# A change to a kernel

A Trainium2 kernel in raw Bass. Each change is traced through the code before it is run; then its result is given, and at the end why.

## The inputs

From the reference program:

~~~python
D_MODEL = 2048
BATCH = 1
SEQ = 256
DEPTH = 1
N_MIXERS = 2
HEAD_DIM = 128
GDN_QK_HEADS = D_MODEL // HEAD_DIM
GDN_V_HEADS = 2 * GDN_QK_HEADS
GDN_CONV = 4
GDN_CHUNK = 64
GDN_DQK = GDN_QK_HEADS * HEAD_DIM
GDN_DV = GDN_V_HEADS * HEAD_DIM
GDN_CONV_CH = 2 * GDN_DQK + GDN_DV
GDN_IN = GDN_CONV_CH + GDN_DV + 2 * GDN_V_HEADS
NSA_Q_HEADS = D_MODEL // HEAD_DIM
NSA_KV_HEADS = NSA_Q_HEADS // 4
NSA_GROUP = NSA_Q_HEADS // NSA_KV_HEADS
N_BRANCH = 3
CMP_LEN = 32
CMP_STRIDE = 16
SLC_LEN = 64
SLC_TOP = 16
WINDOW = 512
NSA_QBLOCK = 64
NSA_DQ = NSA_Q_HEADS * HEAD_DIM
NSA_DKV = NSA_KV_HEADS * HEAD_DIM
NSA_IN = NSA_DQ + 6 * NSA_DKV + NSA_Q_HEADS * N_BRANCH
_FF_RAW = -(-8 * D_MODEL // 3)
D_FF = -(-_FF_RAW // 256) * 256
ROPE_THETA = 10000.0
POS_OFFSET_MAX = 32768
LN_EPS = 1e-5
NORM_EPS = 1e-6
ALPHA_DN = (2 * DEPTH) ** 0.25
BETA_DN = (8 * DEPTH) ** -0.25
CHUNK = 64
CONV_WIDTH = D_MODEL
CONV_K = 3
SSM_WIDTH = D_MODEL // 2
SSM_GROUP = 16
SSM_STATE = 64
def setup_inputs(seed=0):
    out = dict(first_inputs(seed))
    for name, value in second_inputs(seed + 1).items():
        if name != "x":
            out[name + "_2"] = value
    return out
def setup_inputs(seed=0):
    import zlib
    import numpy as np
    out = dict(_drawn_inputs(seed))
    spreads = {}
    factors = {'mod_b': 4.884,
     'ln_b': 3.617,
     'gdn_norm_w': 3.353,
     'norm_g_2': 5.887,
     'a_re_2': 64.0,
     'a_im_2': 64.0,
     'log_dt_2': 64.0,
     'b_re_2': 64.0,
     'b_im_2': 64.0,
     'c_re_2': 64.0,
     'c_im_2': 64.0,
     'b_glu_2': 200.0,
     'final_g_2': 22.039,
     'd_skip_2': 4.817,
     'w_glu_2': 7.005,
     'w_out_b_2': 4.262}
    for name, (base, spread) in spreads.items():
        noise = np.random.default_rng([zlib.crc32(name.encode()), seed]).standard_normal(out[name].shape)
        drawn = base * np.exp(spread * noise) if base else spread * noise
        out[name] = __import__('jax').numpy.asarray(drawn.astype(out[name].dtype))
    for name, factor in factors.items():
        out[name] = (out[name] * factor).astype(out[name].dtype)
    return out
~~~

## The kernel

This version passes the check below. Parts that the changes do not touch are left out, as marked.

~~~python
import math
from contextlib import ExitStack
import concourse.bass as bass
import concourse.mybir as mybir
F32 = mybir.dt.float32
F32R = mybir.dt.float32r
ALU = mybir.AluOpType
ACT = mybir.ActivationFunctionType
P = 128
T = 256
TT = T // P
D = 2048
KD = D // P
NH = 32
NQK = 16
NIT = NQK // 2
VH = 4
# ... lines 18 to 24 left out
LEVELS = (2, 4, 8, 16, 32)
BIG = -1.0e30
V_MODB, V_C, V_FG = 0, 96, 112
V_LNG, V_LNB, V_NG, V_CW2 = 128, 160, 192, 208
V_CW = 256
V_NW, V_BGLU, V_DSK = 512, 513, 521
# ... lines 31 to 50 stand in the diff
CK_HYB = CK_FD + 8
CK_MIX = CK_HYB + 32
# ... lines 53 to 69 left out
C_V, C_BG, C_CG, C_ZA, C_U, C_ZB, C_GA, C_GB = 0, 2048, 4096, 6144, 8192, 9216, 10240, 12288
MAGIC = 12582912.0
# ... lines 72 to 78 stand in the diff
MOD_SEQ = [c + 4 * i for c in range(4) for i in range(2)]
def build(nc, A, out):
    ctx = ExitStack()
    with ctx:
        def sb(name, shape, dt=F32):
            return ctx.enter_context(nc.sbuf_tensor(name, shape, dt))
        def sem(name):
            return ctx.enter_context(nc.semaphore(name))
        ident = sb("ident", [P, P])
        ones = sb("ones", [P, P])
        mneg = sb("mneg", [P, P])
# ... lines 90 to 92 left out
        identc = masks[:, 5, 0:64]
        pick2 = masks[0:2 * NH, 5, 64:64 + NH]
        vc = sb("vc", [P, 640])
        modt = sb("modt", [P, 96])
# ... lines 97 to 108 left out
        at = [0]
# ... lines 110 to 119 left out
        oT = take(NH, T)
# ... lines 121 to 123 left out
        acc = take(2, 512)
        mod_at = [at[0] + 2048 * i for i in range(3)]
        pend = take(8, T)
        zpend = take(VH, T)
        qk = take(4, T)
        vT = take(VH, T)
        zt = take(8, P)
        Xb = take(8, P)
        tb_at = at[0]
        Tb = take(8, P)
        Xc = Xb.rearrange("p a b -> p (a b)")[:, 0:512].rearrange("p (n t) -> p n t", t=64)
        Ub = take(8, P)
        Tc, Uc = (Tb.rearrange("p a b -> p (a b)")[:, 512 * i:512 * (i + 1)].rearrange("p (n t) -> p n t", t=64)
                  for i in range(2))
        sqb = Xb.rearrange("p a b -> p (a b)")
        rnb = Tb.rearrange("p a b -> p (a b)")
        db_at = at[0]
        dTb = take(8, P)
        lTb = take(8, P)
        mod_at.append(at[0])
        aTb = take(8, P)
        vtok = take(8, P)
        kg_at = at[0]
        kg0 = take(VH, P)
        vn0 = take(VH, P)
        vn1, rhs1, ob, oz = kg0, vn0, dTb, lTb
        Sb = take(VH, P)
        rowm = take(VH, P)
        msum = take(8)
        take(VH * P - 8)
        tk = take(7, NH)
        tkc = take(7, VH)
        cwc = take(4, 8)
        ssq = take(8)
        rstd = take(8)
        sel = rstd[:, 0:1]
        bT = take(T)
        aT = take(T)
        wba = arena[:, kg_at:kg_at + 1024]
        wm = [arena[:, o:o + 2048].rearrange("p (k n) -> p k n", n=512) for o in mod_at] + mw
        gx = take(4, T)
        cstage = gx[0:KD, 0, 0:P]
        alog = take(4)
# ... lines 167 to 178 left out
        o_s = [over("oh", x_at, NH, T), over("ol", arena_at, NH, T)]
        h_s = [over("hh", h_at, KD, T), over("hl", x_at, KD, T)]
        res = arena[:, A1:B1].rearrange("p (t n) -> p t n", t=TT)
        at[0] = 0
# ... lines 183 to 191 left out
        at[0] = B2
# ... lines 193 to 212 left out
        at[0] = -(-at[0] // 8) * 8
# ... lines 214 to 222 left out
        at[0] = 0
# ... lines 224 to 229 left out
        at[0] = B1
# ... lines 231 to 253 left out
        at[0] = 0
# ... lines 255 to 257 left out
        at[0] = gb_at
# ... lines 259 to 261 left out
        def slot(n):
            return 4 * (n % 2) + n // 2
        def compact(bank):
            return bank[:].rearrange("p (a c) -> p a c", a=2)[:, :, 0:256].rearrange("p a (m t) -> p a m t", t=64)
        def four(x):
            return x.rearrange("p (a m) t -> p a m t", a=2)
        def by_n(x):
            return x.rearrange("p a m t -> p m a t")
        def heads(x):
            return x.rearrange("p (m a) t -> p m a t", a=2)
        def fl(x):
            return x.rearrange("p a b -> p (a b)")
# ... lines 274 to 276 left out
        pd = [ctx.enter_context(nc.psum_tensor(f"pd{i}", [P, 1024], F32)) for i in range(2)]
# ... lines 278 to 294 left out
        s_h1, s_h2, s_h3 = sem("s_h1"), sem("s_h2"), sem("s_h3")
        s_wb1, s_wb2 = sem("s_wb1"), sem("s_wb2")
# ... lines 297 to 302 stand in the diff
        s_pe = sem("s_pe")
        s_v = sem("s_v")
        s_a = sem("s_a")
        s_g = sem("s_g")
        s_cst = sem("s_cst")
        s_p0 = sem("s_p0")
        s_a0 = sem("s_a0")
        s_v0 = sem("s_v0")
# ... lines 311 to 329 left out
        s_oh = sem("s_oh")
        s_os = sem("s_os")
        s_osv = sem("s_osv")
# ... lines 333 to 369 left out
            def link(ins):
                n[0] += 1
                ins.then_inc(own, 1)
                eng.wait_ge(own, n[0])
# ... lines 374 to 390 left out
            def mod_load(t):
                if t >= 6:
                    sp.wait_ge(s_md, t - 5)
                k, ch = 4 * (t % 4), MOD_SEQ[t // 4]
                sp.dma_start(wm[t % 6], mod_w[:, k:k + 4, ch * 512:(ch + 1) * 512]).then_inc(s_mod[t % 6], 16)
# ... lines 396 to 493 left out
        def _(pool):
            link, restart = chain(pool, s_gg)
            def mod_load(base, t):
                pool.wait_ge(s_acc, base + (t - 1))
                k = t % 4
                pool.dma_start(mw[t % 2], mod_w[:, 4 * k:4 * k + 4, bass.ds(base * 128 + (t // 4) * 512, 512)])\
                    .then_inc(s_mw[t % 2], 16)
# ... lines 501 to 507 left out
            with nc.allow_non_contiguous_dma("gate weights"):
                pool.dma_start(wba.rearrange("p (k n) -> p k n", k=KD), w_in[:, :, GB:GB + 64]).then_inc(s_wba, 16)
                pool.dma_start(alog[0:NH, 0:1], A["gdn_a_log"].rearrange("a h -> h a")).then_inc(s_wba, 16)
                pool.dma_start(alog[0:NH, 1:2], A["gdn_dt_bias"].rearrange("a h -> h a")).then_inc(s_wba, 16)
            nc.gpsimd.memset(ones[:], 1.0).then_inc(s_cst, 1)
# ... lines 513 to 528 left out
            def batch(it, o_low=None):
                restart()
                rows = gcT[0:2 * NH, 0:P].unsqueeze(1).broadcast_to([2 * NH, VH, P])
                pick = pick2[:, bass.ds(it * VH, VH)].unsqueeze(2).broadcast_to([2 * NH, VH, P])
                nc.gpsimd.tensor_tensor(rowm[0:2 * NH], rows, pick, ALU.mult).then_inc(s_g, 1)
                if o_low:
                    o_low(1)
                for t in range(2):
                    mod_load(it * 8 + 32, t)
                for t in range(1, 22):
# ... lines 539 to 547 stand in the diff
                        low(it + 2, t)
            def o_low(i):
                pool.wait_ge(s_oh, i + 1)
                k = slice(4 * i, 4 * i + 4)
                flat4 = lambda x: x.rearrange("p a b -> p (a b)")
                nc.gpsimd.tensor_tensor(flat4(o_s[1][:, k, :]), flat4(oT[:, k, :]), flat4(o_s[0][:, k, :]).bitcast(F32),
                                        ALU.subtract).then_inc(s_os, 1)
            gcT = gx[:, 3, :]
            pool.wait_ge(s_low, 4 + 21)
            for t in range(21, NCH):
                low(0, t)
# ... lines 559 to 565 stand in the diff
            restart()
            pool.wait_ge(s_v, NIT * len(VO))
# ... lines 568 to 628 left out
        def _(pe):
            def tr(dst, src):
                n = src.shape[0]
                return nc.tensor.transpose(dst, src, ident[0:n, 0:n])
# ... lines 633 to 712 left out
            def ochunk(c):
                if c == 0:
                    pe.wait_ge(s_zo, NIT)
                if c == 12:
                    pe.wait_ge(s_cd, NIT * 2)
                pe.wait_ge(s_low, NIT * NCH + (c + 5))
                g, kp = c // 12, c % 12
                if c == 0:
                    pe.wait_ge(s_osv, 1)
                elif 2 <= c < 12:
                    pe.wait_ge(s_os, kp // 2)
                for h in range(TT):
                    for k in range(2):
                        for i, (x, w) in enumerate(((0, wh), (0, wl), (1, wh))):
                            m = nc.tensor.matmul(halves(pg[g])[:, h, :], o_s[x][:, 2 * kp + k, h * P:(h + 1) * P],
                                                 w[c % RING][:, k, :], skip_group_check=True,
                                                 start=(kp == 0 and k == 0 and i == 0), stop=False)
                m.then_inc(s_pk, 1)
# ... lines 731 to 741 left out
            for c in range(4):
                pe.wait_ge(s_h3, c + 1)
                m = gate_sums(c)
                if c == 3:
                    m.then_inc(s_p0, 1)
# ... lines 747 to 762 left out
                gchunk(0, 6 * c + 3)
                if c < 2:
# ... lines 765 to 775 stand in the diff
                gchunk(0, 6 * c + 5)
                if c < 2:
# ... lines 778 to 783 stand in the diff
                bp, bv, ba, bg = it * len(PEO), it * len(VO), it * len(AO), it * len(GO)
                def V(name): pe.wait_ge(s_v, bv + VO[name])
# ... lines 786 to 826 stand in the diff
                    return bank[64 * half:64 * half + 64, col:col + 64]
                def crossed(s, b, n):
                    return (b, slot(n)) if s == 2 else (n % 2, 4 * b + n // 2)
# ... lines 830 to 832 left out
                def flip_blocks(bank, src, at):
                    for n in range(8):
                        for b in range(2):
                            r = slice(64 * b, 64 * b + 64)
# ... lines 837 to 845 stand in the diff
                            m = nc.tensor.matmul(block(pd[par], n % 2, n // 2), lTb[0:64, n, 64:P], Tc[0:64, n, :],
                                                 start=True, stop=True)
                    else:
                        for b, n in each_block():
                            r = slice(64 * b, 64 * b + 64)
                            m = nc.tensor.matmul(block(pd[par], *crossed(s, b, n)), lTb[r, n, r], Tc[r, n, :],
# ... lines 852 to 864 stand in the diff
                        r = slice(64 * half, 64 * half + 64)
                        m = nc.tensor.matmul(block(pd[par], b, slot(n)), Uc[r, i, :], Xc[r, i, :], start=True, stop=True)
                    m.then_inc(s_pe, 1)
# ... lines 868 to 882 left out
                    t.then_inc(s_pe, 1)
# ... lines 884 to 888 left out
                par ^= 1
                for n in range(8):
                    r = slice(64 * (n % 2), 64 * (n % 2) + 64)
# ... lines 892 to 963 stand in the diff
                for n in range(4):
                    for k in range(2):
                        for i, (w, x) in enumerate(((wh, 0), (wh, 1), (wl, 0))):
# ... lines 967 to 1154 left out
        def _(act):
# ... lines 1156 to 1216 left out
            def gate_logs():
                act.wait_ge(s_p0, 7)
                a(gx[0:NH, 2, :], pd[0][0:NH, 512:512 + T], ACT.Sigmoid).then_inc(s_a0, 1)
# ... lines 1220 to 1223 left out
                a(bT[0:NH], bT[0:NH], ACT.Ln, bias=cst[0:NH, 3:4]).then_inc(s_a0, 1)
                a(alog[0:NH, 2:3], alog[0:NH, 0:1], ACT.Exp).then_inc(s_a0, 1)
            def gate_tokens():
                act.wait_ge(s_p0, 8)
                act.wait_ge(s_v0, V0["gc"])
                a(tk[:, 0:4, :].rearrange("p a b -> p (a b)"), pd[0][:, 512:512 + 4 * NH], ACT.Copy).then_inc(s_a0, 1)
                a(tk[:, 4, :], pd[0][:, 512 + NH:512 + 2 * NH], ACT.Exp).then_inc(s_a0, 1)
                a(tk[:, 6, :], pd[0][:, 512 + 4 * NH:512 + 5 * NH], ACT.Exp).then_inc(s_a0, 1)
            def tap(g, grp):
                if isinstance(g, int) and g == 0:
                    act.wait_ge(s_pk, 20 + 2 * grp + RING)
                else:
                    act.wait_ge(s_pk, g * NCH + (8 * (grp + 1) + RING))
                for n in range(4):
                    a(pend[:, grp * 4 + n, :], pg[grp][:, n * T:(n + 1) * T], ACT.Copy,
                      scale=cwc[:, 3, grp * 4 + n:grp * 4 + n + 1]).then_inc(s_cv, 1)
            def z_out(g):
# ... lines 1241 to 1281 stand in the diff
                        a(four(Uc).rearrange("p b m t -> p m b t"),
                          pd[par][:, 0:512].rearrange("p (m b t) -> p m b t", b=2, t=64), ACT.Copy).then_inc(s_a, 1)
                    else:
# ... lines 1285 to 1287 left out
                        a(Uc[0:64, 0:4, :], pd[par][0:64, 512:768].rearrange("p (n t) -> p n t", t=64), ACT.Copy)\
                            .then_inc(s_a, 1)
                    par ^= 1
# ... lines 1291 to 1320 stand in the diff
            gh(0, 22)
# ... lines 1322 to 1336 stand in the diff
                    if t < 22:
                        gh(j + 1, t + 2)
                    elif taps:
                        gh(j + 2, t - 22)
                    else:
                        act.wait_ge(s_pk, N_GDN + t - 21)
                        high(0, 0, t - 22)
                    if t == 8 and taps:
                        tap(j + 1, 0)
                    if t == 16 and taps:
                        tap(j + 1, 1)
                    if t in STEP_AT:
                        next(steps)
                for _ in steps:
                    pass
            def turn(j, more=None):
                z_out(j + 1)
# ... lines 1354 to 1362 stand in the diff
                a(wh[c % 4][:], wraw[c % 4], ACT.Copy).then_inc(s_hc, 1)
            def stream(j, per, c, n, events={}):
# ... lines 1365 to 1371 left out
            def o_high(i):
                k = slice(4 * i, 4 * i + 4)
                a(fl(o_s[0][:, k, :]), fl(oT[:, k, :]), ACT.Copy).then_inc(s_oh, 1)
# ... lines 1375 to 1382 left out
            act.wait_ge(s_v, (NIT - 1) * len(VO) + VO["og"])
            o_high(7)
            def ga1_out():
                act.wait_ge(s_pp, 1)
                a(ga1_row[:, 0:1024], pd[0][:], ACT.Copy, bias=1.0)
                a(ga1_row[:, 1024:D], pd[1][:], ACT.Copy, bias=1.0).then_inc(s_ap, 1)
# ... lines 1389 to 1520 left out
        def _(dve):
# ... lines 1522 to 1539 left out
            def hidden_low(c):
                dve.wait_ge(s_h2, c + 1)
                x4, h4, l4 = (b[:, 4 * c:4 * c + 4, :].rearrange("p a b -> p (a b)") for b in (xT, h_s[0], h_s[1]))
# ... lines 1543 to 1547 left out
            def mod_half(base, t, half):
                if half == 0:
                    dve.wait_ge(s_mw[t % 2], base * 8 + (16 * (t // 2 + 1) - 8 * 32))
                for k in range(2 * half, 2 * half + 2):
                    kk = (t % 4) * 4 + k
                    dst = acc[:, (t // 4) % 2, :]
                    if kk == 0:
                        m = v.tensor_scalar(dst, mw[t % 2][:, k, :], condt[:, kk:kk + 1], None, ALU.mult)
                    else:
                        m = stt(out=dst, in0=mw[t % 2][:, k, :], scalar=condt[:, kk:kk + 1], in1=dst,
                                op0=ALU.mult, op1=ALU.add)
                    if k < 3:
                        link(m)
                if half == 1:
                    m.then_inc(s_acc, 1)
                    dve.wait_ge(s_acc, base + t + 1)
# ... lines 1564 to 1576 left out
            def taps(g):
# ... lines 1578 to 1580 left out
            taps(0).then_inc(s_v0, 1)
# ... lines 1582 to 1591 left out
            for c in range(4):
# ... lines 1593 to 1606 left out
                else:
# ... lines 1608 to 1627 stand in the diff
                        dve.wait_ge(s_cv, g * 8 + 4 * grp + 4)
                    for n in range(4):
                        tile = grp * 4 + n
                        m = stt(out=pend[:, tile, sh:T], in0=pg[grp][:, n * T:(n + 1) * T - sh],
                                scalar=cwc[:, 3 - sh, tile:tile + 1], in1=pend[:, tile, sh:T],
                                op0=ALU.mult, op1=ALU.add)
                    if sh < 3:
                        link(m)
# ... lines 1636 to 1641 stand in the diff
                def Ac(name): dve.wait_ge(s_a, ba + AO0 + AO[name])
# ... lines 1643 to 1651 stand in the diff
                else:
                    dve.sem_inc(s_v, 1)
                Ac("rn")
                done(v.tensor_tensor(qk.rearrange("p a b -> p (a b)"), qk.rearrange("p a b -> p (a b)"), rnb, ALU.mult))
                PEw("rows")
# ... lines 1657 to 1663 stand in the diff
                PEw("gram")
                Ac("exp")
# ... lines 1666 to 1672 stand in the diff
                for b in range(2):
# ... lines 1674 to 1688 stand in the diff
                                         msk[s][:, 0:64].unsqueeze(1).unsqueeze(1).broadcast_to([P, 2, 4, 64]), ALU.mult))
                    par ^= 1
# ... lines 1691 to 1696 left out
                PEw("x64")
# ... lines 1698 to 1760 stand in the diff
            def stream(j, per, c, n, events={}):
# ... lines 1762 to 1765 left out
                        events[t]()
            def used(j, per, c):
                dve.wait_ge(s_ck, j * per + (c + 5))
            dve.sem_inc(s_lc, 4)
            dve.wait_ge(s_oh, 1)
# ... lines 1771 to 1777 stand in the diff
            low(0, 0, 1)
            finish(NIT - 1)
            low(0, 0, 2)
# ... lines 1781 to 1787 stand in the diff
                link(v.tensor_scalar(sc2p, modt[:, 4 * KD:5 * KD], 1.0, None, ALU.add))
# ... lines 1789 to 1818 left out
            def exp(o, x):
# ... lines 1820 to 2107 left out
~~~

## The check

Each version is built for the chip and then run in the instruction-level simulator with its race detector on. The run must end, and the outputs must be finite and agree with the reference within bounds. A version can fail by a data race, a semaphore race, a deadlock, NaN or inf, wrong values, a read of memory that it has not written, or a refusal by the build. The simulator fills memory that was never written with NaN and refuses most reads of bytes that still belong to an earlier tile.

## Change 1, to the kernel above

~~~diff
--- before.py
+++ after.py
@@ -31,20 +31,19 @@
 V_ROWS = (128, 128, 128, 128, 17)
 def order(*names):
     return {n: i + 1 for i, n in enumerate(names)}
-PEO = order("ssq", "rows", "vtok", "gram", "ktok", "t2", "x2", "tx2", "u2", "x4", "tx4", "u4", "x8",
-            "tx8", "u8", "x16", "tx16", "u16", "x32", "tx32", "u32", "x64", "ux64", "v0", "s", "o0", "r",
-            "qs", "v1", "o1", "mod", "otr")
-VO = order("scal", "qkn", "dt", "lt", "u2", "at", *[f"{a}{s}" for s in LEVELS for a in ("x", "t")],
-           "x64", "u64", "o0", "rhs1", "o1", "oz", "on", "og", "modt")
-AO = order("rn", "exp", "vtok", "kg", "t2", *[f"u{s}" for s in LEVELS], "v0", "s", "qs", "v1",
-           "rstd", "qkv", "z")
+PEO = order("ssq", "rows", "gram", "ktok", "t2", "x2", "tx2", "u2", "x4", "tx4", "u4", "x8",
+            "tx8", "u8", "x16", "tx16", "u16", "x32", "tx32", "u32", "x64", "ux64", "v0", "md0", "s", "o0", "r",
+            "qs", "v1", "o1", "md1")
+VO = order("scal", "qkn", "dt", "lt", "lm", "at", "tc", "uc", *[f"{a}{s}" for s in LEVELS for a in ("x", "t")],
+           "x64", "u64", "md0", "o0", "rhs1", "o1", "oz", "md1", "on", "og")
+AO = order("rn", "exp", "kg", "vtok", "z", *[f"u{s}" for s in LEVELS], "v0", "s", "qs", "v1", "qkv", "rstd")
 GO = order("rowm")
 LN_QSCALE = -0.5 * math.log(128.0)
 N_VEC = 12
 NCH = 24
 N_GDN = NCH * (NIT + 1)
 RING = 3
-PAUSE = (1, 4)
+PAUSE = (3, 4, 23)
 CK_FF = 40
 CK_FB = CK_FF + 16
 CK_FD = CK_FB + 24 * (KF // 4 - 1)
@@ -72,7 +71,7 @@
 LN2_HI = 0.693359375
 LN2_LO = math.log(2.0) - LN2_HI
 TURN = (6.28125, 0.0019350051879882812, 2 * math.pi - 6.28125 - 0.0019350051879882812)
-AO0 = 2
+AO0 = 1
 N_CST = 1 + 4 + 1 + 1 + 6
 A0 = {"cond": 1, "vec": 3, "x0": 4, "x3": 7, "beta": 8, "sp": 10, "tok": 13}
 V0 = {"cw": 1, "gc": 2, "tok": 3}
@@ -297,6 +296,7 @@
         s_cd = sem("s_cd")
         s_qk = sem("s_qk")
         s_sq1 = sem("s_sq1")
+        s_ot = sem("s_ot")
         s_zo = sem("s_zo")
         s_cv = sem("s_cv")
         s_acc = sem("s_acc")
@@ -539,9 +539,7 @@
                     if o_low and t < 6:
                         o_low(t + 1)
                     low(it + 1, t + 2)
-                    if t == 4:
-                        mod_load(it * 8 + 32, 2)
-                    if t >= 8 and t % 2 == 0 and t <= 16:
+                    if t >= 6 and t % 2 == 0 and t <= 16:
                         mod_load(it * 8 + 32, t // 2 - 1)
                 if not o_low:
                     for t in range(RING):
@@ -559,7 +557,7 @@
             for t in range(RING):
                 low(1, t)
             pool.wait_ge(s_md, 32)
-            pool.wait_ge(s_v0, V0["tok"])
+            pool.wait_ge(s_v0, V0["gc"])
             with pool.Fori(0, NIT - 1) as j:
                 batch(j)
             batch(NIT - 1, o_low)
@@ -765,11 +763,6 @@
                     mod_part(8 * c + 14)
                 elif c == 2:
                     mod_cols(7)
-                else:
-                    pe.wait_ge(s_v0, V0["gc"])
-                    for t, (row, w) in enumerate(((3, 0), (3, 1), (2, 0), (2, 1), (0, 0))):
-                        m = tr(pd[0][:, 512 + t * NH:512 + (t + 1) * NH], gx[0:NH, row, w * P:(w + 1) * P])
-                    m.then_inc(s_p0, 1)
                 gchunk(0, 6 * c + 4)
                 if c < 2:
                     mod_part(8 * c + 15)
@@ -778,6 +771,10 @@
                     mod_cols(2 * c + 3)
                     for t in range(8 * c + 16, 8 * c + 19):
                         mod_part(t)
+            pe.wait_ge(s_v0, V0["gc"])
+            for t, (row, w) in enumerate(((3, 0), (3, 1), (2, 0), (2, 1), (0, 0))):
+                m = tr(pd[0][:, 512 + t * NH:512 + (t + 1) * NH], gx[0:NH, row, w * P:(w + 1) * P])
+            m.then_inc(s_p0, 1)
             def pdv(i):
                 return pd[i][:].rearrange("p (c h t) -> p c h t", c=TT, h=VH)
             def delta(it):
@@ -786,41 +783,41 @@
                 def Ac(name): pe.wait_ge(s_a, ba + AO0 + AO[name])
                 pe.wait_ge(s_sq1, it + 1)
                 if it:
-                    pe.wait_ge(s_v, bv - len(VO) + VO["og"])
+                    pe.wait_ge(s_v, bv - len(VO) + VO["md1"])
+                else:
+                    pe.wait_ge(s_a0, A0["tok"])
                 for n in range(2):
                     m = nc.tensor.matmul(pd[0][:, n * 512:(n + 1) * 512], ones[:], sqb[:, n * 512:(n + 1) * 512],
                                          start=True, stop=True)
                 m.then_inc(s_pe, 1)
-                pe.wait_ge(s_v, bv)
+                yield
+                Ac("rn")
                 pe.wait_ge(s_g, bg + GO["rowm"])
                 for n in range(2):
                     r = slice(NH * n, NH * (n + 1))
-                    m = nc.tensor.matmul(pd[1][:, n * 512:(n + 1) * 512], ones[r, :],
+                    m = nc.tensor.matmul(pd[0][:, n * 512:(n + 1) * 512], ones[r, :],
                                          rowm[r].rearrange("p a b -> p (a b)"), start=True, stop=True)
                 m.then_inc(s_pe, 1)
                 yield
-                Ac("rn")
-                for c in range(TT):
-                    for h in range(VH):
-                        m = tr(pdv(0)[:, c, h], vT[:, h, c * P:(c + 1) * P])
-                m.then_inc(s_pe, 1)
-                yield
                 V("qkn")
-                Ac("vtok")
+                if it:
+                    pe.wait_ge(s_v, bv)
                 for w in range(2):
                     for c in range(TT):
                         for h in range(2):
-                            m = nc.tensor.matmul(pd[0][:, w * 512 + (c * 2 + h) * P:w * 512 + (c * 2 + h + 1) * P],
+                            m = nc.tensor.matmul(pd[1][:, w * 512 + (c * 2 + h) * P:w * 512 + (c * 2 + h + 1) * P],
                                                  qk[:, 2 + h, c * P:(c + 1) * P],
                                                  qk[:, (2 if w == 0 else 0) + h, c * P:(c + 1) * P],
                                                  start=True, stop=True)
                 m.then_inc(s_pe, 1)
                 V("dt")
                 for h in range(2):
-                    m = tr(pd[1][:, h * P:(h + 1) * P], qk[:, 2 + h, 0:P])
+                    tr(pd[0][:, h * P:(h + 1) * P], qk[:, 2 + h, 0:P])
+                for h in range(VH):
+                    m = tr(pd[0][:, 512 + h * P:512 + (h + 1) * P], vT[:, h, 0:P])
                 m.then_inc(s_pe, 1)
                 yield
-                V("u2")
+                V("lm")
                 Ac("kg")
                 def block(bank, half, i):
                     col = 512 * (i // 4) + 64 * (i % 4)
@@ -837,9 +834,13 @@
                             m = nc.tensor.matmul(block(bank, b, slot(n)), src[r, at(n), :], ident[r, r],
                                                  start=True, stop=True)
                     return m
-                flip_blocks(pd[1], Uc, slot).then_inc(s_pe, 1)
-                yield
-                par = 0
+                flip_blocks(pd[0], Uc, slot)
+                for h in range(VH):
+                    col = 512 * (h // 2) + 256 + P * (h % 2)
+                    m = tr(pd[0][:, col:col + P], vT[:, h, P:T])
+                m.then_inc(s_pe, 1)
+                yield
+                par = 1
                 def x_step(s):
                     if s == 64:
                         for n in range(8):
@@ -852,13 +853,16 @@
                                                  start=True, stop=True)
                     m.then_inc(s_pe, 1)
                 V("at")
-                Ac("t2")
+                V("tc")
                 x_step(2)
                 yield
                 for s in LEVELS:
                     V(f"x{s}")
                     if s > 2:
                         Ac(f"u{s // 2}")
+                    else:
+                        V("uc")
+                        Ac("vtok")
                     par ^= 1
                     for b, n in each_block():
                         half, i = crossed(s, b, n)
@@ -892,72 +896,74 @@
                     u = Ub[r, n, 64:P] if n % 2 else Uc[r, n // 2, :]
                     m = nc.tensor.matmul(block(pd[par], 0, slot(n)), Xc[r, n // 2, :], u, start=True, stop=True)
                 m.then_inc(s_pe, 1)
-                assert par == 0
+                assert par == 1
                 yield
                 V("u64")
+                def mod_flip(i):
+                    pe.wait_ge(s_acc, it * 8 + 36 + 4 * i)
+                    for q in range(4):
+                        m = tr(pd[0][:, 512 + q * P:512 + (q + 1) * P], acc[:, i, q * P:(q + 1) * P])
+                    m.then_inc(s_pe, 1)
                 for h in range(VH):
-                    m = nc.tensor.matmul(pd[1][:, h * P:(h + 1) * P], Ub[:, h, :], vtok[:, h, :], start=True, stop=True)
+                    m = nc.tensor.matmul(pd[0][:, h * P:(h + 1) * P], Ub[:, h, :], vtok[:, h, :], start=True, stop=True)
                 m.then_inc(s_pe, 1)
+                mod_flip(0)
                 yield
                 Ac("v0")
                 for h in range(VH):
-                    m = nc.tensor.matmul(pd[0][:, h * P:(h + 1) * P], kg0[:, h, :], vn0[:, h, :], start=True, stop=True)
+                    m = nc.tensor.matmul(pd[1][:, h * P:(h + 1) * P], kg0[:, h, :], vn0[:, h, :], start=True, stop=True)
                 m.then_inc(s_pe, 1)
                 for h in range(VH):
-                    m = nc.tensor.matmul(pd[0][:, 512 + h * P:512 + (h + 1) * P], aTb[:, h, :], vn0[:, h, :],
+                    m = nc.tensor.matmul(pd[1][:, 512 + h * P:512 + (h + 1) * P], aTb[:, h, :], vn0[:, h, :],
                                          start=True, stop=True)
                 m.then_inc(s_pe, 1)
                 yield
                 Ac("s")
                 for h in range(VH):
-                    m = nc.tensor.matmul(pd[1][:, h * P:(h + 1) * P], qk[:, 2 + h // 2, P:T], Sb[:, h, :],
+                    m = nc.tensor.matmul(pd[0][:, h * P:(h + 1) * P], qk[:, 2 + h // 2, P:T], Sb[:, h, :],
                                          start=True, stop=True)
                 m.then_inc(s_pe, 1)
+                V("md0")
                 for h in range(VH):
-                    m = nc.tensor.matmul(pd[1][:, 512 + h * P:512 + (h + 1) * P], qk[:, h // 2, P:T], Sb[:, h, :],
+                    m = nc.tensor.matmul(pd[0][:, 512 + h * P:512 + (h + 1) * P], qk[:, h // 2, P:T], Sb[:, h, :],
                                          start=True, stop=True)
                 m.then_inc(s_pe, 1)
                 yield
                 V("rhs1")
                 for h in range(VH):
-                    m = nc.tensor.matmul(pd[0][:, h * P:(h + 1) * P], Ub[:, VH + h, :], rhs1[:, h, :],
+                    m = nc.tensor.matmul(pd[1][:, h * P:(h + 1) * P], Ub[:, VH + h, :], rhs1[:, h, :],
                                          start=True, stop=True)
                 m.then_inc(s_pe, 1)
                 yield
                 Ac("v1")
                 Ac("qs")
                 for h in range(VH):
-                    m = nc.tensor.matmul(pd[1][:, h * P:(h + 1) * P], aTb[:, VH + h, :], vn1[:, h, :],
+                    m = nc.tensor.matmul(pd[0][:, h * P:(h + 1) * P], aTb[:, VH + h, :], vn1[:, h, :],
                                          start=True, stop=True)
                 m.then_inc(s_pe, 1)
-                yield
-                V("o1")
-                pe.wait_ge(s_acc, it * 8 + 40)
-                for q in range(8):
-                    m = tr(pd[1][:, q * P:(q + 1) * P], acc[:, q // 4, (q % 4) * P:(q % 4 + 1) * P])
-                m.then_inc(s_pe, 1)
+                mod_flip(1)
                 yield
                 V("on")
                 for c in range(TT):
                     for h in range(VH):
-                        m = tr(pdv(0)[:, c, h], oz[:, c * VH + h, :])
-                m.then_inc(s_pe, 1)
-                yield
-            def beside(steps, project):
+                        m = tr(pdv(1)[:, c, h], oz[:, c * VH + h, :])
+                m.then_inc(s_ot, 1)
+                yield
+            def beside(steps, before, project):
+                project(0)
                 next(steps)
+                if before:
+                    next(before)
                 for c in range(1, NCH):
                     project(c)
                     if c not in PAUSE:
                         next(steps)
-                for _ in steps:
-                    pass
-            gchunk(1, 0)
-            for j in range(NIT - 2):
-                beside(delta(j), lambda c: gchunk(j + 1, c))
-                gchunk(j + 2, 0)
-            beside(delta(NIT - 2), lambda c: gchunk(NIT - 1, c))
-            ochunk(0)
-            beside(delta(NIT - 1), ochunk)
+                return steps
+            steps = None
+            for j in range(NIT - 1):
+                steps = beside(delta(j), steps, lambda c: gchunk(j + 1, c))
+            steps = beside(delta(NIT - 1), steps, ochunk)
+            next(steps)
             def chunk(j, per, c, bank, act, k0, first, last):
                 pe.wait_ge(s_lc, j * per + (c + 5))
                 s = c % 4
@@ -1241,41 +1247,43 @@
                 act.wait_ge(s_pk, g * NCH + (NCH + RING))
                 a(zpend.rearrange("p a b -> p (a b)"), (pd[1] if isinstance(g, int) and g == 0 else pg[0])[:], ACT.Copy)\
                     .then_inc(s_zo, 1)
-            def silus(g):
+            def silu_qk(g):
+                act.wait_ge(s_cd, g * 2 + 1)
+                a(qk.rearrange("p a b -> p (a b)"), pend[:, 0:4, :].rearrange("p a b -> p (a b)"), ACT.Silu).then_inc(s_qk, 1)
+            def silu_v(g):
                 act.wait_ge(s_cd, g * 2 + 2)
-                a(qk.rearrange("p a b -> p (a b)"), pend[:, 0:4, :].rearrange("p a b -> p (a b)"), ACT.Silu).then_inc(s_qk, 1)
                 a(vT.rearrange("p a b -> p (a b)"), pend[:, 4:8, :].rearrange("p a b -> p (a b)"), ACT.Silu).then_inc(s_a, 1)
             def silu_z(g):
                 act.wait_ge(s_zo, g + 1)
                 a(zt.rearrange("p a b -> p (a b)"), zpend.rearrange("p a b -> p (a b)"), ACT.Silu).then_inc(s_a, 1)
-            def delta(it):
+            def delta(it, more):
                 bp, bv = it * len(PEO), it * len(VO)
                 def PEw(name): act.wait_ge(s_pe, bp + PEO[name])
                 def V(name): act.wait_ge(s_v, bv + VO[name])
                 def squares(n0):
                     for n in range(n0, n0 + VH):
-                        link(a(Xb[:, n, :], ob[:, n, :], ACT.Square, accum_out=ssq[:, n:n + 1]))
+                        link(a(Tb[:, n, :], ob[:, n, :], ACT.Square, accum_out=ssq[:, n:n + 1]))
                 restart()
-                nc.scalar.preload_act_table_set("natural_log_exp_and_others")
                 PEw("ssq")
                 link(a(rnb, pd[0][:], ACT.Ln, bias=cst[:, 0:1]))
                 link(a(rnb[:, 0:512], rnb[:, 0:512], ACT.Exp, scale=-0.5, bias=cst[:, 2:3]))
                 a(rnb[:, 512:1024], rnb[:, 512:1024], ACT.Exp, scale=-0.5).then_inc(s_a, 1)
+                yield
                 V("dt")
                 a(dTb.rearrange("p a b -> p (a b)"), dTb.rearrange("p a b -> p (a b)"), ACT.Exp).then_inc(s_a, 1)
                 yield
-                PEw("vtok")
-                a(vtok.rearrange("p a b -> p (a b)"), pd[0][:], ACT.Copy).then_inc(s_a, 1)
-                yield
                 PEw("ktok")
                 for h in range(VH):
-                    m = a(kg0[:, h, :], pd[1][:, (h // 2) * P:(h // 2 + 1) * P], ACT.Copy, scale=tkc[:, 6, h:h + 1])
-                m.then_inc(s_a, 1)
-                yield
-                PEw("t2")
-                a(heads(Tc), by_n(compact(pd[1])), ACT.Copy).then_inc(s_a, 1)
-                yield
-                par = 0
+                    a(kg0[:, h, :], pd[0][:, (h // 2) * P:(h // 2 + 1) * P], ACT.Copy, scale=tkc[:, 6, h:h + 1])
+                a(vtok[:, 0:VH, :].rearrange("p a b -> p (a b)"), pd[0][:, 512:1024], ACT.Copy).then_inc(s_a, 1)
+                yield
+                V("tc")
+                a(vtok[:, VH:8, :].rearrange("p (a b) t -> p a (b t)", a=2),
+                  pd[0][:].rearrange("p (a c) -> p a c", a=2)[:, :, 256:512], ACT.Copy).then_inc(s_a, 1)
+                yield
+                silu_z(it)
+                yield
+                par = 1
                 for s in LEVELS:
                     PEw(f"u{s}")
                     if s < 32:
@@ -1291,30 +1299,37 @@
                     yield
                 PEw("v0")
                 for h in range(VH):
-                    m = a(vn0[:, h, :], pd[1][:, h * P:(h + 1) * P], ACT.Copy, scale=tkc[:, 2, h:h + 1])
+                    m = a(vn0[:, h, :], pd[0][:, h * P:(h + 1) * P], ACT.Copy, scale=tkc[:, 2, h:h + 1])
                 m.then_inc(s_a, 1)
                 yield
                 PEw("s")
-                a(Sb.rearrange("p a b -> p (a b)"), pd[0][:, 0:512], ACT.Copy).then_inc(s_a, 1)
+                a(Sb.rearrange("p a b -> p (a b)"), pd[1][:, 0:512], ACT.Copy).then_inc(s_a, 1)
                 yield
                 PEw("qs")
                 for h in range(VH):
-                    m = a(ob[:, VH + h, :], pd[1][:, 512 + h * P:512 + (h + 1) * P], ACT.Copy, scale=tkc[:, 4, h:h + 1])
+                    m = a(ob[:, VH + h, :], pd[0][:, 512 + h * P:512 + (h + 1) * P], ACT.Copy, scale=tkc[:, 4, h:h + 1])
                 m.then_inc(s_a, 1)
                 V("o0")
                 squares(0)
                 yield
                 PEw("v1")
                 for h in range(VH):
-                    m = a(vn1[:, h, :], pd[0][:, h * P:(h + 1) * P], ACT.Copy, scale=tkc[:, 3, h:h + 1])
+                    m = a(vn1[:, h, :], pd[1][:, h * P:(h + 1) * P], ACT.Copy, scale=tkc[:, 3, h:h + 1])
                 m.then_inc(s_a, 1)
+                if more:
+                    silu_qk(it + 1)
+                    silu_v(it + 1)
+                else:
+                    act.wait_ge(s_a, it * len(AO) + AO0 + AO["v1"])
+                    act.sem_inc(s_a, 1)
+                nc.scalar.preload_act_table_set("natural_log_exp_and_others")
                 yield
                 V("o1")
                 squares(VH)
                 link(a(rstd, ssq, ACT.Ln, scale=1.0 / P, bias=cst[:, 0:1]))
                 a(rstd, rstd, ACT.Exp, scale=-0.5).then_inc(s_a, 1)
                 yield
-            STEP_AT = (1, 3, 4, 6, 9, 11, 13, 15, 17, 19, 20, 21, 22, 23)
+            STEP_AT = (1, 2, 3, 6, 7, 9, 11, 13, 15, 17, 19, 20, 21, 22, 23)
             act.wait_ge(s_v0, V0["cw"])
             gate_logs()
             gh(0, 21)
@@ -1322,15 +1337,16 @@
             tap(0, 0)
             gh(0, 23)
             tap(0, 1)
-            gate_tokens()
+            silu_qk(0)
             gh(1, 0)
             gh(1, 1)
             z_out(0)
             gh(1, 2)
-            silus(0)
-            silu_z(0)
+            silu_v(0)
+            nc.scalar.preload_act_table_set("natural_log_exp_and_others")
+            gate_tokens()
             def beside(j, taps=True):
-                steps = delta(j)
+                steps = delta(j, taps)
                 for t in range(1, 24):
                     if t < 6 and not taps:
                         o_high(t + 1)
@@ -1354,9 +1370,6 @@
                 if more:
                     more()
                 gh(j + 2, 2)
-                silus(j + 1)
-                act.wait_ge(s_v, j * len(VO) + VO["oz"])
-                silu_z(j + 1)
             def high(j, per, c):
                 act.wait_ge(s_w[c % 4], j * (4 * per) + (W_GDN + 16 * (c // 4 + 1)))
                 act.wait_ge(s_ck, j * per + (c + 1))
@@ -1608,20 +1621,6 @@
                     for n in range(18, 21):
                         first_low(n)
             dve.wait_ge(s_cst, N_CST)
-            dve.wait_ge(s_a0, A0["sp"])
-            v.memset(Ub[64:P, :, 0:64], 0.0)
-            gxv = lambda r: gx[0:NH, r, :]
-            link(stt(out=gxv(1), in0=aT[0:NH], scalar=0.0, in1=bT[0:NH], op0=ALU.max, op1=ALU.add))
-            link(v.tensor_scalar(gxv(1), gxv(1), alog[0:NH, 2:3], -1.0, ALU.mult, ALU.mult))
-            link(v.memset(gxv(0), 1.0))
-            for c in range(TT):
-                link(v.tensor_tensor_scan(gx[0:NH, 3, c * P:(c + 1) * P], gx[0:NH, 0, c * P:(c + 1) * P],
-                                          gx[0:NH, 1, c * P:(c + 1) * P], 0.0, ALU.mult, ALU.add))
-            v.tensor_copy(gx[NH:2 * NH, 3, 0:P], gx[0:NH, 3, P:T])
-            v.tensor_scalar(gx[0:NH, 0, 0:P], gx[0:NH, 3, 0:P], -1.0, gx[0:NH, 3, P - 1:P], ALU.mult, ALU.add)\
-                .then_inc(s_v0, 1)
-            dve.wait_ge(s_a0, A0["tok"])
-            v.tensor_scalar(tk[:, 5, :], tk[:, 4, :], -1.0, None, ALU.mult).then_inc(s_v0, 1)
             def conv(g, grp):
                 for sh in range(1, 4):
                     if sh == 1:
@@ -1636,6 +1635,29 @@
                     else:
                         m.then_inc(s_cd, 1)
                     yield
+            def squares(it):
+                dve.wait_ge(s_qk, it + 1)
+                fq = qk.rearrange("p a b -> p (a b)")
+                v.tensor_tensor(sqb, fq, fq, ALU.mult).then_inc(s_sq1, 1)
+            for _ in conv(0, 0):
+                pass
+            dve.wait_ge(s_a0, A0["sp"])
+            v.memset(Ub[64:P, :, 0:64], 0.0)
+            gxv = lambda r: gx[0:NH, r, :]
+            link(stt(out=gxv(1), in0=aT[0:NH], scalar=0.0, in1=bT[0:NH], op0=ALU.max, op1=ALU.add))
+            link(v.tensor_scalar(gxv(1), gxv(1), alog[0:NH, 2:3], -1.0, ALU.mult, ALU.mult))
+            link(v.memset(gxv(0), 1.0))
+            for c in range(TT):
+                link(v.tensor_tensor_scan(gx[0:NH, 3, c * P:(c + 1) * P], gx[0:NH, 0, c * P:(c + 1) * P],
+                                          gx[0:NH, 1, c * P:(c + 1) * P], 0.0, ALU.mult, ALU.add))
+            v.tensor_copy(gx[NH:2 * NH, 3, 0:P], gx[0:NH, 3, P:T])
+            v.tensor_scalar(gx[0:NH, 0, 0:P], gx[0:NH, 3, 0:P], -1.0, gx[0:NH, 3, P - 1:P], ALU.mult, ALU.add)\
+                .then_inc(s_v0, 1)
+            squares(0)
+            for _ in conv(0, 1):
+                pass
+            dve.wait_ge(s_a0, A0["tok"])
+            v.tensor_scalar(tk[:, 5, :], tk[:, 4, :], -1.0, None, ALU.mult).then_inc(s_v0, 1)
             def delta(it, mods):
                 bp, ba, bv = it * len(PEO), it * len(AO), it * len(VO)
                 def PEw(name): dve.wait_ge(s_pe, bp + PEO[name])
@@ -1643,9 +1665,6 @@
                 def done(m): m.then_inc(s_v, 1)
                 restart()
                 dve.wait_ge(s_v0, V0["tok"])
-                dve.wait_ge(s_qk, it + 1)
-                fq = qk.rearrange("p a b -> p (a b)")
-                v.tensor_tensor(sqb, fq, fq, ALU.mult).then_inc(s_sq1, 1)
                 link(v.tensor_copy(tkc, tk[:, :, bass.ds(it * VH, VH)]))
                 if mods:
                     done(taps(it + 1))
@@ -1657,7 +1676,7 @@
                 for c in range(TT):
                     for h in range(VH):
                         n = c * VH + h
-                        m = stt(out=dTb[:, n, :], in0=pd[1][:, n * P:(n + 1) * P], scalar=tkc[:, c, h:h + 1], in1=mneg[:],
+                        m = stt(out=dTb[:, n, :], in0=pd[0][:, n * P:(n + 1) * P], scalar=tkc[:, c, h:h + 1], in1=mneg[:],
                                 op0=ALU.subtract, op1=ALU.min)
                 done(m)
                 yield
@@ -1666,7 +1685,7 @@
                 for c in range(TT):
                     for h in range(VH):
                         n, b = c * VH + h, c * 2 + h // 2
-                        m = stt(out=lTb[:, n, :], in0=pd[0][:, b * P:(b + 1) * P], scalar=tkc[:, 2 + c, h:h + 1],
+                        m = stt(out=lTb[:, n, :], in0=pd[1][:, b * P:(b + 1) * P], scalar=tkc[:, 2 + c, h:h + 1],
                                 in1=dTb[:, n, :], op0=ALU.mult, op1=ALU.mult)
                 done(m)
                 dve.wait_ge(s_v, bv + VO["lt"])
@@ -1674,15 +1693,20 @@
                     r = slice(64 * b, 64 * b + 64)
                     m = v.tensor_tensor(by_n(four(Uc[r])), heads(lTb[r, :, r]),
                                         m1t[r, 0:64].unsqueeze(1).unsqueeze(1).broadcast_to([64, 4, 2, 64]), ALU.mult)
-                link(m)
-                done(v.tensor_tensor(Uc, identc.unsqueeze(1).broadcast_to([P, 8, 64]), Uc, ALU.subtract))
+                done(m)
                 for b in range(4):
                     m = v.tensor_tensor(aTb[:, 2 * b:2 * b + 2, :],
-                                        pd[0][:, 512 + b * P:512 + (b + 1) * P].unsqueeze(1).broadcast_to([P, 2, P]),
+                                        pd[1][:, 512 + b * P:512 + (b + 1) * P].unsqueeze(1).broadcast_to([P, 2, P]),
                                         dTb[:, 2 * b:2 * b + 2, :], ALU.mult)
                 done(m)
                 yield
-                par = 0
+                PEw("t2")
+                done(v.tensor_tensor(heads(Tc), identc.unsqueeze(1).unsqueeze(1).broadcast_to([P, 4, 2, 64]),
+                                     by_n(compact(pd[0])), ALU.subtract))
+                dve.wait_ge(s_v, bv + VO["lm"])
+                done(v.tensor_tensor(Uc, identc.unsqueeze(1).broadcast_to([P, 8, 64]), Uc, ALU.subtract))
+                yield
+                par = 1
                 for s in LEVELS:
                     PEw(f"x{s}")
                     done(v.tensor_tensor(four(Xc), compact(pd[par]),
@@ -1698,63 +1722,62 @@
                 done(v.tensor_copy(Xc[:, 0:4, :].rearrange("p a b -> p (a b)"), pd[par][:, 0:256]))
                 yield
                 PEw("ux64")
-                done(v.tensor_scalar(heads(Ub[0:64, :, 64:P]), by_n(compact(pd[0])[0:64]), -1.0, None, ALU.mult))
-                yield
+                done(v.tensor_scalar(heads(Ub[0:64, :, 64:P]), by_n(compact(pd[1])[0:64]), -1.0, None, ALU.mult))
+                yield
+                PEw("md0")
+                mod_sum(it, 0)
                 PEw("o0")
-                done(v.tensor_copy(ob[:, 0:VH, :].rearrange("p a b -> p (a b)"), pd[0][:, 512:1024]))
+                done(v.tensor_copy(ob[:, 0:VH, :].rearrange("p a b -> p (a b)"), pd[1][:, 512:1024]))
                 yield
                 PEw("r")
                 for h in range(VH):
-                    m = stt(out=rhs1[:, h, :], in0=pd[1][:, h * P:(h + 1) * P], scalar=tkc[:, 5, h:h + 1],
+                    m = stt(out=rhs1[:, h, :], in0=pd[0][:, h * P:(h + 1) * P], scalar=tkc[:, 5, h:h + 1],
                             in1=vtok[:, VH + h, :], op0=ALU.mult, op1=ALU.add)
                 done(m)
                 yield
                 PEw("o1")
+                Ac("qs")
                 done(v.tensor_tensor(ob[:, VH:8, :].rearrange("p a b -> p (a b)"),
-                                     ob[:, VH:8, :].rearrange("p a b -> p (a b)"), pd[1][:, 0:512], ALU.add))
+                                     ob[:, VH:8, :].rearrange("p a b -> p (a b)"), pd[0][:, 0:512], ALU.add))
                 dve.wait_ge(s_v, bv + VO["o1"])
-                dve.wait_ge(s_a, ba + AO0)
+                Ac("z")
                 done(v.tensor_tensor(oz, ob, zt, ALU.mult))
+                PEw("md1")
+                mod_sum(it, 1)
+                if mods:
+                    squares(it + 1)
                 dve.wait_ge(s_v, bv + VO["oz"])
                 Ac("rstd")
                 done(v.tensor_tensor(oz, oz, rstd.unsqueeze(2).broadcast_to([P, 8, P]), ALU.mult))
                 yield
-            def columns(it):
-                def PEw(name): dve.wait_ge(s_pe, it * len(PEO) + PEO[name])
-                PEw("mod")
-                link(v.tensor_reduce(msum, pd[1][:].rearrange("p (q t) -> p q t", t=P), mybir.AxisListType.X, ALU.add))
-                v.tensor_tensor(modt[:, bass.ds(it * 8 + 32, 8)], msum,
-                                vc[:, bass.ds(it * 8 + V_MODB + 32, 8)], ALU.add).then_inc(s_v, 1)
+            def mod_sum(it, i):
+                link(v.tensor_reduce(msum[:, 4 * i:4 * i + 4], pd[0][:, 512:1024].rearrange("p (q t) -> p q t", t=P),
+                                     mybir.AxisListType.X, ALU.add))
+                col = it * 8 + 32 + 4 * i
+                v.tensor_tensor(modt[:, bass.ds(col, 4)], msum[:, 4 * i:4 * i + 4], vc[:, bass.ds(col + V_MODB, 4)],
+                                ALU.add).then_inc(s_v, 1)
             def finish(it):
-                def PEw(name): dve.wait_ge(s_pe, it * len(PEO) + PEO[name])
-                PEw("otr")
-                m = v.tensor_scalar(oT[:, bass.ds(it * VH, VH), :].rearrange("p h (c t) -> p c h t", c=TT),
-                                    pd[0][:].rearrange("p (c h t) -> p c h t", c=TT, h=VH), vc[:, V_NW:V_NW + 1], None,
-                                    ALU.mult)
-                m.then_inc(s_v, 1)
-            for grp in range(2):
-                for _ in conv(0, grp):
-                    pass
+                dve.wait_ge(s_ot, it + 1)
+                v.tensor_scalar(oT[:, bass.ds(it * VH, VH), :].rearrange("p h (c t) -> p c h t", c=TT),
+                                pd[1][:].rearrange("p (c h t) -> p c h t", c=TT, h=VH), vc[:, V_NW:V_NW + 1], None,
+                                ALU.mult).then_inc(s_v, 1)
             def mods(base, t):
-                if t == 0:
-                    mod_half(base, 0, 0)
-                if t < 15:
-                    mod_half(base, (t + 1) // 2, (t + 1) % 2)
+                if t < 16:
+                    mod_half(base, t // 2, t % 2)
             with dve.Fori(0, NIT - 1) as j:
                 steps = delta(j, True)
-                for t in range(17):
+                for t in range(18):
                     next(steps, None)
-                    if t == 4:
+                    if t == 5:
                         first = conv(j + 1, 0)
-                    if 4 <= t < 7:
+                    if 5 <= t < 8:
                         next(first)
-                    if t == 12:
+                    if t == 13:
                         second = conv(j + 1, 1)
-                    if 12 <= t < 15:
+                    if 13 <= t < 16:
                         next(second)
                     mods(j * 8 + 32, t)
                 finish(j)
-                columns(j)
             def low(j, per, c):
                 dve.wait_ge(s_hc, j * per + (c + 1))
                 v.tensor_tensor(wl[c % 4][:], wraw[c % 4], wh[c % 4][:].bitcast(F32), ALU.subtract).then_inc(s_lc, 1)
@@ -1771,7 +1794,7 @@
             v.tensor_tensor(fl(o_s[1][:, 0:4, :]), fl(oT[:, 0:4, :]), fl(o_s[0][:, 0:4, :]).bitcast(F32),
                             ALU.subtract).then_inc(s_osv, 1)
             steps = delta(NIT - 1, False)
-            for t in range(17):
+            for t in range(18):
                 next(steps, None)
                 mods(NIT * 8 + 24, t)
             low(0, 0, 0)
@@ -1781,7 +1804,6 @@
             dve.wait_ge(s_oh, 8)
             v.tensor_tensor(fl(o_s[1][:, 28:32, :]), fl(oT[:, 28:32, :]), fl(o_s[0][:, 28:32, :]).bitcast(F32),
                             ALU.subtract).then_inc(s_osv, 1)
-            columns(NIT - 1)
             def factors():
                 restart()
                 lng, lnb = vc[:, V_LNG:V_LNG + KD], vc[:, V_LNB:V_LNB + KD]
~~~

### Trace

1. Hunks in order.
- PEO, VO and AO are re-ordered to 31, 28 and 16 entries. PAUSE becomes (3, 4, 23) and AO0 becomes 1.
- A new semaphore `s_ot` appears.
- Pool: mod loads for tiles 2..7 fall at t=6,8,..,16, and the gate wait becomes `V0["gc"]`.
- PE prologue: the gate transposes move behind gchunk(0,23).
- PE delta: pd[0] and pd[1] swap roles. `rows` goes to pd[0] after `rn`. The vT transposes join `ktok` and `t2`. `mod_flip` is split into md0 and md1. otr increments `s_ot`.
- PE `beside`: it calls `project(0)` itself, takes one step of the previous generator, and returns the generator undrained.
- ACT: silus are split, vtok is copied in halves, silu_z joins delta, squares go to Tb, and there are 15 steps.
- DVE: gate work sits between conv(0,0) and conv(0,1), `squares` is hoisted, tc and uc are added, `mod_sum` replaces `columns`, `finish` waits on `s_ot`, and the loop has 18 steps.

2. Do the counts match the tables?
- ACT: silu_v(0) gives s_a=1=AO0. Then rn 2, exp 3, kg 4 (on the first vtok copy), vtok 5, z 6, u2..u32 7..11, v0 12, s 13, qs 14, v1 15, qkv 16, rstd 17. That is 16 per iteration. In the last one, `act.sem_inc(s_a, 1)` after a wait on v1 supplies qkv.
- DVE: scal 1, qkn 2, dt 3, lt 4, lm 5, at 6, tc 7, uc 8, levels 9..18, x64 19, u64 20, md0 21, o0 22, rhs1 23, o1 24, oz 25, md1 26, on 27, og 28.
- PE: v0 23, md0 24, s 25, o0 26, r 27, qs 28, v1 29, o1 30, md1 31, with otr on `s_ot`. All agree.

3. PSUM reuse early in delta. `ssq` overwrites pd[0] after the previous md1. `rows` overwrites it after `Ac("rn")`, and ktok after `V("dt")`. t2 waits on `Ac("kg")`, whose increment sits on the later copy of that ACT group. Gram takes pd[1] after `s_v >= bv`, which covers the previous og read.
Can ACT and DVE meet in one bank at t2? DVE reads columns 0:256 and 512:768, while ACT reads 256:512 and 768:1024 of the same two banks. The Trainium skill's PSUM page makes two engines on one bank and quadrant a collision even at disjoint columns. ACT's `V("tc")` orders its read behind DVE's, and tx2's `Ac("vtok")` guards the overwrite.

4. PSUM late in delta. v0 fills pd[0] columns 0:512 and md0 fills 512:1024, a different bank from the one ACT reads for v0. qs reuses the second bank after `V("md0")`. o1 follows `V("rhs1")` and `Ac("v1")`, and md1 follows `Ac("qs")`. otr takes pd[1] after `V("on")`. These accesses close.

5. SBUF lifetimes. silu_qk(it+1) overwrites qk after `PEw("v1")`, so the r and qs matmuls are done. squares(it+1) overwrites Xb on DVE after ux64. The ACT squares write Tb after Tc and Uc are dead. oz = lTb is rewritten by the next lt only after `finish`, which waits for otr's read. Whether anything in the left-out prologue lines occupies Xb at squares(0) cannot be settled from the printed lines.

6. Mod tiles. DVE halves run at t=0..15, two per tile. Tile 3 brings s_acc to it*8+36 at t=7, before md0 is required at t=15. Tile 7 brings it to it*8+40 at t=15, before md1. Pool at t=16 waits for tile 5, finished at DVE t=11. No cycle there.

7. PE generator length. The printed yields are ssq, rows, gram/ktok, t2 and x2, then the level steps, ux64, v0/md0, s/o0, r/qs, v1, o1/md1 and otr. Some level lines are left out. A tx yield and a u-plus-next-x yield per level give 22 in all.
`beside` takes one step after `project(0)` and one for each of c=1..23 except 3, 4 and 23, so 21 steps. Exactly one remains, otr. That matches the single `next(before)` and the lone final `next(steps)`.

8. First trip: j=0 has before=None, and otr(0) is left over. Middle trip, j=3: gchunk(4,0), ssq(3), then `next(before)` issues otr(2). DVE in iteration 2 sits in `finish(2)` with `dve.wait_ge(s_ot, 3)`.
Does gchunk(4,0) or ssq(3) need anything after finish(2)? ssq(3) needs s_sq1 >= 4, given by squares(3) inside delta(2), and md1 of iteration 2. Both precede finish(2). ACT's gh(4,..) and z_out do not wait on og in the printed lines. The middle trips run through.

9. Last trip: `steps = beside(delta(NIT - 1), steps, ochunk)` with NIT=8. The passed generator is delta(6), holding otr(6). The otrs already issued are 0..5, so s_ot=6. The first action is now `project(0)`, which is `ochunk(0)`.

10. What does ochunk(0) wait on? Besides s_zo >= 8 and s_low, its c == 0 branch has `pe.wait_ge(s_osv, 1)`. The printed increments of s_osv are two on DVE. The first is the `o_s[1][:, 0:4, :]` subtraction, printed after the `dve.Fori(0, NIT - 1)` loop and before `steps = delta(NIT - 1, False)`. The second comes after finish(NIT - 1), later still.

11. Can DVE reach that subtraction? The loop runs j=0..6 and its body ends with `finish(j)`. At j=6 this is `dve.wait_ge(s_ot, 7)`. The seventh increment of s_ot is otr(6)'s `m.then_inc(s_ot, 1)`, issued by `next(before)`. In `beside` that line comes after `project(0)` and `next(steps)`, so it sits behind ochunk(0) on the PE stream.

12. The cycle: PE at ochunk(0) waits for s_osv >= 1. DVE gives it only after finish(6), which waits for s_ot >= 7. PE gives that only after ochunk(0). PE runs its stream in order, so the wait blocks the later transposes.
Could otr(6) have been issued earlier? Only if `beside` exhausted delta(6), but then the following `next(before)` and final `next(steps)` would have no step left. The old code had no such cycle: `for _ in steps: pass` drained delta(NIT-2), otr included, before ochunk(0), and finish waited on a PE count already issued.

13. Remaining places. The last delta's `dve.sem_inc(s_v, 1)` still follows a `link`, which waits out the earlier DVE work. Pool's weaker `gc` wait covers gx row 3, which is all that rowm reads. Neither produces an earlier fault.

14. Weighing: the hoisted buffers and bank swaps are ordered by printed waits, apart from the unseen prologue overlays. The cycle at ochunk(0), otr(6) and finish(6) does not depend on timing and stops the kernel on every schedule. The forecast is a deadlock at the turn into the last delta.

Verdict before the run: it deadlocks (chance of passing: 4 in 100).

### Result

The version deadlocked.

~~~text
DeadlockException: Deadlock detected!
simulate(): machine quiescent with 40 timeline(s) still parked — deadlock:
  core 0 I-1823: parked on SemWait { wait: SyncWait { sync_type: semaphore, id: 122, ant_name: Some("s_hi"), wait_mode: sem_ge_imm, wait_value: Some(196), wait_reg: None }, receive_overhead_ns: 35 }
  core 0 I-18430: parked on SemWait { wait: SyncWait { sync_type: semaphore, id: 124, ant_name: Some("s_pk"), wait_mode: sem_ge_imm, wait_value: Some(196), wait_reg: None }, receive_overhead_ns: 8 }
  core 0 I-22489: parked on SemWait { wait: SyncWait { sync_type: semaphore, id: 134, ant_name: Some("s_ot"), wait_mode: sem_ge_reg, wait_value: None, wait_reg: Some("DVE_tmp_20080") }, receive_overhead_ns: 11 }
[cut]
~~~

## Trying a fix

Steps 10 to 12 found it: `s_ot` in the message, with its register count, is `finish(6)` inside the DVE loop, awaiting the seventh transpose. The repair is to issue otr(6) before `ochunk(0)`. The last turn alone needs this; `gchunk(j + 1, 0)` has no such dependence.

~~~diff
--- before.py
+++ after.py
@@ -963,5 +963,6 @@
             for j in range(NIT - 1):
                 steps = beside(delta(j), steps, lambda c: gchunk(j + 1, c))
-            steps = beside(delta(NIT - 1), steps, ochunk)
+            next(steps)
+            steps = beside(delta(NIT - 1), None, ochunk)
             next(steps)
             def chunk(j, per, c, bank, act, k0, first, last):
~~~

`next(steps)` now issues otr(6) once `on` of iteration 6 is counted, which needs no output chunk. `finish(6)` can then run, the subtraction raises `s_osv`, and `ochunk(0)` proceeds. Each otr is still issued once, so `s_ot` ends at 8, and gram(7) still waits for `finish(6)` before taking pd[1]. The risk is a fault in the last delta or the left-out code behind it, which the deadlock kept from running. Chance of passing: 83 in 100.

The patched version passed the check.

The pass confirms that issuing otr(6) ahead of `ochunk(0)` ends the deadlock and that the last delta runs through; it was not run on a chip. That `gchunk(j + 1, 0)` has no such wait rests partly on left-out lines, though the failing run did reach `finish(6)`. The printed part of the message gives neither the count awaited on `s_ot` nor PE's own wait; that these are 7 and the wait on `s_osv` follows from the code, and the pass agrees with it. This is a cure. It gives up `ochunk(0)` being issued ahead of otr(6). Taking the `o_s[1][:, 0:4, :]` subtraction ahead of `finish(6)` is another place; the code that gives the first `s_oh` increment, which that subtraction awaits, stands partly in left-out lines.

## Why change 1 failed

The deciding rule comes from the code: a wait can never pass when every increment that would satisfy it lies behind that same wait, through another engine's wait. Before the change, `for _ in steps: pass` drained `delta(NIT - 2)`, its otr included, ahead of `ochunk(0)`, which kept these lines safe. A chip would hang too: the Trainium skill's page "Debugging Trainium Hangs" names unsatisfiable semaphore waits as a cause.

The trace in hindsight. Steps 9 to 12 decided it. Step 13 is false in "gx row 3, which is all that rowm reads": the multiply also reads `pick2`; gx row 3 is only its gate data. Step 7's 22 yields rested partly on left-out level lines, and step 6's t=15 for md0 likewise. The patched version, which takes the leftover step with `next(steps)` and ends with one more, supports step 7's one remaining step. Step 5's doubt about the memory under Xb at `squares(0)` was open; the patched version leaves `squares(0)` as it was and passed, which settles it for the simulator only.

To carry over. When a software pipeline leaves a generator's last step to the next trip, check every trip, and above all the one where the companion work changes, here `gchunk` to `ochunk`: nothing issued before the leftover step may wait for an increment that comes only after another engine's wait for that step.
